# A change to a kernel

A Trainium2 kernel in raw Bass. Each change is traced through the code before it is run; then its result is given, and at the end why.

## The inputs

From the reference program:

~~~python
D_MODEL = 2048
BATCH = 1
SEQ = 256
DEPTH = 1
HEAD_DIM = 128
N_HEADS = 4
BRANCH_WIDTH = N_HEADS * HEAD_DIM
N_BRANCHES = 4
DIFF_DIM = HEAD_DIM // 2
IDX_HEADS = 16
IDX_DIM = 64
TOPK_MAX = 256
DILATED_CONFIGS = ((128, 1), (512, 4), (2048, 16))
N_BUCKETS = 32
MAX_DISTANCE = 2048
BLOCK_Q = 128
RMS_EPS = 1e-6
N_BIAS_HEADS = 3 * N_HEADS
QKV_COLS = 3 * BRANCH_WIDTH
IN_SIZES = (N_BRANCHES * BRANCH_WIDTH, N_BRANCHES * D_MODEL, QKV_COLS, IDX_HEADS * IDX_DIM,
            IDX_DIM, IDX_HEADS, QKV_COLS, N_HEADS, QKV_COLS, QKV_COLS)
IN_OFFSETS = tuple(int(o) for o in np.cumsum(IN_SIZES)[:-1])
N_IN = int(sum(IN_SIZES))
MIX_WIDTH = D_MODEL
GROUP_WIDTH = MIX_WIDTH // 4
N_HEADS_PER_MIXER = GROUP_WIDTH // HEAD_DIM
CHUNK = 128
SHORT_CONV = 3
CONFORMER_CONV = 31
POOL_WINDOWS = (2, 4, 8, 16)
POOL_GROUP = GROUP_WIDTH // len(POOL_WINDOWS)
D_FF = ((8 * D_MODEL // 3 + 255) // 256) * 256
PLE_DIM = 256
EPS = 1e-6
A_COLS = 2 * GROUP_WIDTH
def setup_inputs(seed=0):
    out = dict(first_inputs(seed))
    for name, value in second_inputs(seed + 1).items():
        if name != "x":
            out[name + "_2"] = value
    return out
def setup_inputs(seed=0):
    import zlib
    import numpy as np
    out = dict(_drawn_inputs(seed))
    spreads = {}
    factors = {'diff_lk1': 5.892,
     'diff_lq2': 6.225,
     'diff_subln_w': 3.534,
     'sgu_ln_g_2': 6.134,
     'sgu_ln_b_2': 33.152,
     'sgu_b_2': 4.474,
     'cf_conv_b_2': 5.005,
     'cf_ln_g_2': 3.726,
     'cf_ln_b_2': 8.0,
     'norm_ple_g_2': 34.9,
     'pool_scale_2': 3.158,
     'norm_ffn_g_2': 3.449}
    for name, (base, spread) in spreads.items():
        noise = np.random.default_rng([zlib.crc32(name.encode()), seed]).standard_normal(out[name].shape)
        drawn = base * np.exp(spread * noise) if base else spread * noise
        out[name] = jnp.asarray(drawn.astype(out[name].dtype))
    for name, factor in factors.items():
        out[name] = (out[name] * factor).astype(out[name].dtype)
    return out
~~~

## The kernel

This version passes the check below. Parts that the changes do not touch are left out, as marked.

~~~python
from contextlib import ExitStack
import numpy as np
import concourse.bass as bass
from concourse import mybir
F32 = mybir.dt.float32
F32R = mybir.dt.float32r
I32 = mybir.dt.int32
ACT = mybir.ActivationFunctionType
ALU = mybir.AluOpType
AX = mybir.AxisListType
NEG = -1.0e30
TAKEN = -3.0e38
EPS = 1e-6
R = 5
H = 4
AHEAD = 3
WARM = 5
CHUNK = 7
UNIT = 2048
GELU = float(0.044715 * np.sqrt(2 / np.pi))
WIDE, NARROW = slice(0, 256), slice(256, 384)
HALVES = ((0, WIDE), (1, NARROW))
def rev(ap, first, n):
    return bass.AP(ap.tensor, ap.offset + first, [list(ap.ap[0]), [-1, n]])
def rows(t, n):
    return bass.AP(t.tensor, t.offset, [[0, 128], [1, n]])
def over(ap, m):
    return ap.unsqueeze(1).to_broadcast([128, m, ap.shape[1]])
def flat(ap):
    return ap.rearrange("p a b -> p (a b)")
def c4(ap):
    return ap.rearrange("p (c t) -> p c t", c=4)
class Group:
    def __init__(self, number, name, kind, W, cols, parts, first):
        self.number, self.name, self.kind, self.W, self.cols, self.parts = number, name, kind, W, cols, parts
        self.first, self.last = first, first + len(parts) - 1
        self.by_act = kind != "T2" and name[0] in ("narrow", "qi", "v", "gate", "v2", "scc", "proj", "ple")
        self.width = {"T2": 256, "narrow": 84}.get(kind, 512)
# ... lines 39 to 45 stand in the diff
        g = Group(len(groups), name, kind, W, cols, parts, len(units))
        groups.append(g)
        for i in range(len(parts)):
            units.append((g, i))
    w_in, w_in2 = A["w_in"][0], A["w_in_2"][0]
    group(("qi", 0), "T", w_in, 11776, K16)
    for h in range(2):
        group(("qi", 1 + h), "T2", w_in, 12288 + 256 * h, K8)
    group(("narrow", 0), "narrow", w_in, None, K8)
    for i, base in enumerate((10240, 12880, 14420, 15956)):
        group(("z", i), "N", w_in, 512 * i, K16)
        group(("v", i), "N", w_in, base + 1024, K16)
        for h in range(2):
            group(("q", 2 * i + h), "T2", w_in, base + 256 * h, K8)
        for h in range(2):
            group(("k", 2 * i + h), "T2", w_in, base + 512 + 256 * h, K8)
    for f in range(4):
        for b in range(4):
            group(("gate", 4 * f + b), "N", w_in, 2048 + 2048 * b + 512 * f, K16)
            group(("branch", 4 * f + b), "N", A["w_branch"][0, b], 512 * f, [[(k, 4 * b + k) for k in range(4)]])
    for f in range(4):
        group(("out", f), "N", A["w_out"][0], 512 * f, K16)
    for h in range(2):
        group(("cf", h), "T", w_in2, (2560 + 256 * h, 3072 + 256 * h), K16)
    group(("v2", 0), "N", w_in2, 512, K16)
    for name, col in (("u2", 0), ("zd", 3584), ("scc", 2048), ("sch", 1024), ("bg", 1536)):
        group((name, 0), "T", w_in2, col, K16)
    for f in range(4):
        group(("out2", f), "N", A["w_out_2"][0], 512 * f, [K16[q] for q in MIX_ORDER])
    def down(js, turn):
        for f in range(4):
            group(("down", 4 * turn + f), "N", A["w_down_2"][0], 512 * f,
                  [[(4 * j + k, 4 * (j % 4) + k) for k in range(4)] for j in js])
    for j in range(11):
        group(("fg", j), "N", A["w_gate_2"][0], 512 * j, K16)
        if j in (4, 8):
            down(range(j - 4, j), j // 4 - 1)
        group(("fu", j), "N", A["w_up_2"][0], 512 * j, K16)
# ... lines 84 to 95 left out
def build_hybrid(nc, A, C, out, scratch):
    with ExitStack() as ctx:
# ... lines 98 to 109 left out
        YH = sb("YH", [128, 16, 256], F32R)
# ... lines 111 to 113 left out
        VC = sb("VC", [128, 93])
# ... lines 115 to 152 left out
            TM = sb("TM", [128, 1024], F32, p1)
        NM = QI[:, 0:6, :].rearrange("p a b -> p (a b)").rearrange("p (h n) -> p h n", h=4)
        MG, THG = [MG0[:, :], MG1[:, :]], [THG0[:, :], THG1[:, :]]
        with ExitStack() as p2:
            MH = sb("MH", [128, 16, 256], F32R, p2)
            ML = sb("ML", [128, 16, 256], F32R, p2)
            X = sb("X", [128, 2, 2048], F32, p2)
            FW = sb("FW", [128, 2048], F32, p2)
        with ExitStack() as p3:
            HP = sb("HP", [128, 4, 288], F32, p3)
            CA = sb("CA", [128, 4, 256], F32, p3)
            CB = sb("CB", [128, 4, 256], F32, p3)
            ST = sb("ST", [128, 3, 256], F32, p3)
            B = sb("B", [128, 4, 1024], F32, p3)
            sb("pad", [128, 1024 * 8 - 1152 - 2048 - 768 - 4096], F32, p3)
            sb("Xagain", [128, 2, 2048], F32, p3)
            B4 = sb("B4", [128, 1088], F32, p3)
            B5 = sb("B5", [128, 1088], F32, p3)
            SW = sb("SW", [128, 4, 128], F32, p3)
            PW = sb("PW", [128, 4, 128], F32, p3)
            LG = sb("LG", [128, 2, 512], F32, p3)
            SB = sb("SB", [128, 256], F32, p3)
            BS = sb("BS", [128, 512], F32, p3)
        with ExitStack() as p4:
            GA = sb("GA", [128, 1024], F32, p4)
            HB = sb("HB", [128, 2, 512], F32, p4)
            THF = sb("THF", [128, 1024], F32, p4)
            PP = sb("PP", [128, 2, 256], F32, p4)
            PH = sb("PH", [128, 2, 256], F32R, p4)
            PL = sb("PL", [128, 2, 256], F32R, p4)
            sb("pad4", [128, 8192 - 3072 - 1536], F32, p4)
            sb("Xlast", [128, 2, 2048], F32, p4)
            PJ = sb("PJ", [128, 2, 2048], F32, p4)
        with ExitStack() as p5:
            FG = sb("FG", [128, 2048], F32, p5)
        OH, LQ, G, JQ = LB, SC[:, 0:256], PB, KI[:, 0:128]
        P1 = B5[:, :].rearrange("p (c n) -> p c n", c=4)
        P2 = B[:, 1:3, :].rearrange("p a b -> p (a b)")[:, 0:1088].rearrange("p (c n) -> p c n", c=4)
        PA = B4[:, :].rearrange("p (c n) -> p c n", c=4)
        SCt = B4[:, 0:1040].rearrange("p (c n) -> p c n", c=4)
        SQ = PW[:, 0:2, :].rearrange("p g d -> p (g d)")
        psA = ctx.enter_context(nc.psum_tensor("psA", [128, 2, 1024], F32))
        psB = ctx.enter_context(nc.psum_tensor("psB", [128, 2, 1024], F32))
        L = [psB[:, 0, 0:384], psB[:, 0, 512:896]]
        L4 = L + [psB[:, 1, 0:384], psB[:, 1, 512:896]]
        PT = psB[:, 1, 0:384]
        OB = psB[:, 1, 512:768]
        JK = psB[:, 0, 0:512]
        quads = [c4(x) for x in (psA[:, 0, :], psA[:, 1, :], psB[:, 0, :], psB[:, 1, :])]
        SPREAD = psB[:, 1, 0:64].rearrange("p (t c) -> p t c", t=2)
        FB, ssp, NW, rx, w0 = small(4), small(4), small(16), small(2), small(2)
        rh, rw, rq, rd, rback = small(2), small(2), small(2), small(2), small(2)
        SUB, lam, pr, s2 = small(1), small(1), small(2), small(2)
        WI, FF, m8 = small(32), small(8), small(16)
        ex, ls, cq = small(8), small(8), small(8)
        nm, sm, ri = small(16), small(16), small(16)
        ssd, rsd, wd = small(8), small(8), small(8)
        ss1, ss2, ss3, ss4, ss5 = small(8), small(8), small(8), small(8), small(9)
        r1, sr, v2, w2_, rr_, hr2, r2h, hr3, r5 = [small(2) for _ in range(9)]
        gm, gv, gy, gw = small(8), small(8), small(8), small(8)
        FC = small(64)
        WI2 = WI.rearrange("p (t c) -> p t c", t=2)
        ls2 = ls.rearrange("p (t c) -> p t c", t=2)
        raw_landed = [sem(f"raw_landed{i}") for i in range(R)]
        hi_made, lo_made, unit_done = sem("hi_made"), sem("lo_made"), sem("unit_done")
        first_landed = [sem(f"first_landed{i}") for i in range(4)]
        first_high, first_low = sem("first_high"), sem("first_low")
        bank_act, bank_dve, crossed = sem("bank_act"), sem("bank_dve"), sem("crossed")
        act_step, dve_step = sem("act_step"), sem("dve_step")
        x_landed = [sem(f"x_landed{i}") for i in range(4)]
        id_landed, vr_landed, rb_landed, oh_landed, fc_landed = [sem(n + "_landed") for n in ("id", "vr", "rb", "oh", "fc")]
        rb_filled, zeros_made, squares_made, rx_made = sem("rb_filled"), sem("zeros_made"), sem("squares_made"), sem("rx_made")
        rd_made, rx_spread, rx_copied, ki_made = sem("rd_made"), sem("rx_spread"), sem("rx_copied"), sem("ki_made")
        nw_turned, nw_made, x_turned, xh_made, xl_made = [sem(n) for n in ("nw_turned", "nw_made", "x_turned", "xh_made", "xl_made")]
        vec_turned, vec_made, sub_made = sem("vec_turned"), sem("vec_made"), sem("sub_made")
        bias_dotted, bias_made, bias_out, bt_landed = [sem(n) for n in ("bias_dotted", "bias_made", "bias_out", "bt_landed")]
        z_tanh = sem("z_tanh")
        spread_done, wi_made, ff_made = sem("spread_done"), sem("wi_made"), sem("ff_made")
        lam_dot, lam_exp = sem("lam_dot"), sem("lam_exp")
        index_dotted, relu_made, index_added = sem("index_dotted"), sem("relu_made"), sem("index_added")
        softlog_made, ls_made, cum_dotted, cq_made = [sem(n) for n in ("softlog_made", "ls_made", "cum_dotted", "cq_made")]
# ... lines 234 to 242 left out
        srd_made, sb_dotted, sb_made = sem("srd_made"), sem("sb_dotted"), sem("sb_made")
        ln_landed, bs_landed, pw_landed, sw_landed = [sem(n + "_landed") for n in ("ln", "bs", "pw", "sw")]
        sw_turned, sw_made = sem("sw_turned"), sem("sw_made")
        cf_tanh, conv_taps, cm_dotted, cm_made, ca_centered, cv_squared = [sem(n) for n in (
            "cf_tanh", "conv_taps", "cm_dotted", "cm_made", "ca_centered", "cv_squared")]
        var_dotted, ca_normed, cn_tanh, cn_made = [sem(n) for n in ("var_dotted", "ca_normed", "cn_tanh", "cn_made")]
        gelu_sq, gelu_in, gelu_th = sem("gelu_sq"), sem("gelu_in"), sem("gelu_th")
        sgu_mean, sgu_sq, sgu_scale, sgu_norm, sgu_v_made = [sem(n) for n in (
            "sgu_mean", "sgu_sq", "sgu_scale", "sgu_norm", "sgu_v_made")]
        spatial_dotted, sgu_made, pool_ready, pool_dotted = [sem(n) for n in (
            "spatial_dotted", "sgu_made", "pool_ready", "pool_dotted")]
        mix_high, mix_low, short_taps = sem("mix_high"), sem("mix_low"), sem("short_taps")
        ffn_scales, p_landed, p_turned, ph_made, pt_made = [sem(n) for n in (
            "ffn_scales", "p_landed", "p_turned", "ph_made", "pt_made")]
        fg_tanh, ple_scale, ple_tanh, ple_sum, fg_landed = [sem(n) for n in (
            "fg_tanh", "ple_scale", "ple_tanh", "ple_sum", "fg_landed")]
        half_done, r5_made, scaled_act, scaled_dve, out_stored = [sem(n) for n in (
            "half_done", "r5_made", "scaled_act", "scaled_dve", "out_stored")]
        groups, units = plan(A)
        n_units = len(units)
        named = {g.name: g for g in groups}
        landed, total_landed = [], [0] * R
        for u, (g, _) in enumerate(units):
            total_landed[u % R] += 0 if u == 0 else 32 if g.kind == "narrow" or not isinstance(g.cols, (int, type(None))) else 16
            landed.append(total_landed[u % R])
        def freed(name):
            return named[name].freed
        def done(name):
            return named[name].last + 1
        def bank(g):
            return psA[:, g.number % 2, :]
        def sums(g):
            ps = bank(g).rearrange("p (c a t) -> p c a t", c=2, a=2)
            return ps[:, :, 0, :], ps[:, :, 1, :]
        def halves(g):
            name, n = g.name
            dst, n = (QI, n + 1) if name == "qi" else ({"q": QT, "k": KT}[name], n % 2)
            return dst[:, 2 * n:2 * n + 2, :]
        MERGED, FIRST, SECOND, HIDDEN, THIRD = 4, 8, 12, 16, 27
        HEADS = {13 + 2 * n: range(4 * n, 4 * n + 4) for n in range(4)}
# ... lines 283 to 289 stand in the diff
        TURN2 = {208 + 4 * f: f for f in range(4)}
        TURN3 = {347 + 3 * f: f for f in range(4)}
        TURNH = {named[("fu", j)].last + 2: j for j in range(11)}
        TAPS = [(j, c) for j in range(31) for c in range(2)]
        CONV = {177 + 9 * h + i: (h, TAPS[2 + CHUNK * i if i else 0:2 + CHUNK * i + CHUNK]) for h in range(2) for i in range(9)}
        LAST = ((0, 0, 512), (1, 0, 256), (1, 256, 256))
        LASTP = (bank(groups[-1])[:, 0:512], bank(groups[-1])[:, 512:768], psB[:, 1, 0:256])
        KINDS = ("dsa", "fox", "diff", "dil")
        JOB0, HEAD0 = (0, 4, 8, 16), (0, 4, 8, 12)
        def jobs(b):
            return [(h, c) for h in range(4) for c in range(2)] if b == 2 else [(h, 0) for h in range(4)]
        def turn_of(b, i):
            if b == 2:
                return ((i - 3) // 2, 2) if i in (3, 5, 7, 9) else None
            return (i - 1, (i - 1) % 2) if 1 <= i <= 4 else None
        def value_of(b, i):
            if b == 2:
                return (i - 4) // 2 if i in (4, 6, 8, 10) else None
            return i - 2 if 2 <= i <= 5 else None
        def heads_before(b, h):
            return {0: 0, 1: 4, 3: 8}[b] + h
        def vec(name):
            return A[name].rearrange("a (r c) -> (a r) c", c=128)
        def cols(f):
            return X[:, :, 512 * f:512 * f + 512]
        def scale_cols(gcol, f):
            return [VC[:, gcol + 4 * f + k:gcol + 4 * f + k + 1] for k in range(4)]
        outv = out[0].rearrange("(t p) n -> p t n", p=128)
        xv = A["x"][0].rearrange("(t p) n -> p t n", p=128)
        def sync_program(e):
            def input_half(c):
                for t in range(2):
                    s = slice(1024 * c, 1024 * c + 1024)
                    e.dma_start(X0[:, t, s], A["x"][0, 128 * t:128 * t + 128, s]).then_inc(x_landed[2 * t + c], 16)
            input_half(0)
            w = A["w_in"][0].rearrange("(k p) n -> p k n", p=128)
            for k in range(4):
                e.dma_start(raw[0][:, 512 * k:512 * k + 512], w[:, k, 11776:12288]).then_inc(first_landed[k], 16)
# ... lines 328 to 351 left out
        def gpsimd_program(e):
# ... lines 353 to 384 left out
            e.dma_start(PW[:, :, :], A["pool_w_2"][0].rearrange("g c d -> c g d")).then_inc(pw_landed, 16)
# ... lines 386 to 391 left out
        def tensor_program(e):
# ... lines 393 to 396 left out
            def operand(name):
                if name in ("branch", "out2", "down"):
                    return YH, YL
# ... lines 400 to 494 left out
            def flip(src, pair):
                ps = c4(psB[:, pair, :])
# ... lines 497 to 632 left out
            def spatial():
                ps, z2 = c4(psB[:, 1, :]), B[:, 0, :].rearrange("p (t n) -> p t n", t=2)
# ... lines 635 to 637 left out
                for h in range(4):
                    for t in range(2):
                        o = ps[:, h, 128 * t:128 * t + 128]
                        x = e.matmul(o, z2[:, t, 128 * h:128 * h + 128], SW[:, h, :], start=True, stop=True)
                x.then_inc(spatial_dotted, 1)
            def channel_sum(dst, src, counted):
                for c in range(4):
                    x = e.matmul(dst, ONE, src[:, c, :], start=c == 0, stop=c == 3)
                x.then_inc(counted, 1)
            def side(u):
                if u == 1:
                    turn_x(1)
                if u == 6:
                    vectors()
                    e.wait_ge(rd_made, 1)
                    e.wait_ge(xl_made, 3)
                    e.matmul(psB[:, 0, 0:256], ONE, RD[:, :], start=True, stop=True).then_inc(rx_spread, 1)
                if u == 7:
                    biases()
                if u == 12:
                    spread()
                if u in HEADS:
                    index_heads(HEADS[u][0] // 4)
                if u == 26:
                    forget_sums()
                if u in FORGET:
                    forget_head(FORGET[u])
                if u in ATTEND:
                    attend(*ATTEND[u])
                if u in ATTENDED:
                    attended(ATTENDED[u])
                if u in MERGE:
                    merge(MERGE[u])
                if u in TURN1:
                    e.wait_ge(h_made, TURN1[u] + 1)
                    turn_h(FIRST + TURN1[u], TURN1[u])
                if u == 172:
                    e.wait_ge(srd_made, 1)
                    e.wait_ge(ss2_made, 4)
                    e.matmul(psB[:, 0, 0:256], ONE, ST[:, 0, :], start=True, stop=True).then_inc(sb_dotted, 1)
                if u == 175:
                    e.wait_ge(sw_landed, 16)
                    e.wait_ge(sb_made, 1)
# ... lines 681 to 687 stand in the diff
                if u == 198:
                    ps, w4 = c4(psB[:, 1, :]), c4(B[:, 3, :])
                    e.wait_ge(pool_ready, 1)
                    e.wait_ge(pw_landed, 16)
                    e.wait_ge(sgu_made, 1)
# ... lines 693 to 699 stand in the diff
                    e.wait_ge(bank_dve, freed(("out2", TURN2[u])))
                    turn_h(SECOND + TURN2[u], TURN2[u])
                if u == 221:
                    ps = psB[:, 0, 0:512].rearrange("p (k t) -> p k t", k=2)
                    e.wait_ge(p_landed, 16)
                    e.wait_ge(ss3_made, 4)
                    for k in range(2):
                        for t in range(2):
                            x = e.transpose(ps[:, k, 128 * t:128 * t + 128], PP[:, t, 128 * k:128 * k + 128], ID[:, :])
                    x.then_inc(p_turned, 1)
                if u in TURNH:
                    j = TURNH[u]
                    e.wait_ge(bank_dve, freed(("fu", j)))
                    e.wait_ge(flip_low, HIDDEN + j)
                    flip(lambda t, k: HB[:, t, 128 * k:128 * k + 128], 1)
                if u in TURN3:
                    e.wait_ge(bank_dve, freed(("down", 8 + TURN3[u])))
                    turn_h(THIRD + TURN3[u], TURN3[u])
            e.wait_ge(zeros_made, 1)
            for _ in range(WARM):
                e.matmul(psA[:, 0, 0:256], QI[:, 0, 0:128], QI[:, 0, :], start=True, stop=True)
            e.wait_ge(id_landed, 32)
            e.transpose(psB[:, 1, 1008:1024], VN[:, :], ID[0:16, 0:16]).then_inc(nw_turned, 1)
            turn_x(0)
            for _ in range(4):
                e.matmul(psB[:, 0, 0:256], QI[:, 0, 0:128], QI[:, 0, :], start=True, stop=True)
            for u in range(n_units - 4):
                side(u)
                unit(u)
                if u == 193:
                    spatial()
            last_group()
        def scalar_program(e):
            steps = [0]
            def finish(x):
                steps[0] += 1
                x.then_inc(act_step, 1)
                e.wait_ge(act_step, steps[0])
            def split(u):
# ... lines 739 to 743 left out
                e.activation(hi[u % H][:, 0:m], raw[u % R][:, 0:m], ACT.Copy).then_inc(hi_made, 1)
            def first_split():
                for k in range(4):
                    s = slice(512 * k, 512 * k + 512)
                    e.wait_ge(first_landed[k], 16)
                    e.activation(hi[0][:, s], raw[0][:, s], ACT.Copy).then_inc(first_high if k < 3 else hi_made, 1)
            def high(n, dst, pair, scale):
                ps = c4(psB[:, pair, :])
                e.wait_ge(flip_turned, n + 1)
                if isinstance(scale, float):
                    e.activation(dst, ps, ACT.Copy, scale=scale).then_inc(flip_high, 1)
                else:
                    for k in range(4):
                        x = e.activation(dst[:, k, :], ps[:, k, :], ACT.Copy, scale=scale[k])
# ... lines 758 to 772 left out
            def turn_x(f):
                e.wait_ge(x_turned, f + 1)
                for k in range(4):
                    c = 4 * f + k
                    e.activation(XH[:, c, :], quads[f][:, k, :], ACT.Copy, scale=NW[:, c:c + 1]).then_inc(xh_made, 1)
            def attend(b, i, u):
                h = value_of(b, i)
                if h is not None and b == 2:
# ... lines 781 to 784 left out
                    for t in range(2):
                        ob = OB[:, 128 * t:128 * t + 128]
                        e.activation(YN[:, t, hs], ob, ACT.Copy)
# ... lines 788 to 791 left out
                if turn:
# ... lines 793 to 797 left out
                    e.activation(PS[:, h % 2, :], PT, ACT.Copy).then_inc(probs_copied, 1)
# ... lines 799 to 826 left out
            def part_high(src, block, scale):
                e.activation(YH[:, 4 * block:4 * block + 4, :], src, ACT.Copy, scale=scale).then_inc(mix_high, 1)
            def side(u):
                if u in EARLY:
# ... lines 831 to 839 left out
                if u == 6:
                    e.wait_ge(vec_turned, 1)
                    e.activation(VC[:, :], psB[:, 1, 0:93], ACT.Copy)
                    e.activation(CW[:, :], psB[:, 1, 512:636], ACT.Copy, scale=0.5).then_inc(vec_made, 1)
                    e.wait_ge(rx_spread, 1)
                    e.activation(RX[:, :], psB[:, 0, 0:256], ACT.Copy).then_inc(rx_copied, 1)
                if u == 7:
                    e.wait_ge(bias_dotted, 1)
                    e.activation(G[0:8, 0, :], psB[0:8, 0, 0:384], ACT.Copy)
                    e.activation(G[0:4, 1, :], psB[0:4, 0, 512:896], ACT.Copy).then_inc(bias_made, 1)
                if u == 12:
                    e.wait_ge(spread_done, 1)
                    e.activation(KI[64:128, :], psB[64:128, 0, 0:256], ACT.Copy)
                    e.wait_ge(rx_made, 1)
                    e.activation(WI2[:, 0, :], SPREAD[:, 0, 0:16], ACT.Copy, scale=rw[:, 0:1])
                    e.activation(WI2[:, 1, :], SPREAD[:, 1, 0:16], ACT.Copy, scale=rw[:, 1:2]).then_inc(wi_made, 1)
# ... lines 856 to 868 left out
                if u == 26:
                    e.wait_ge(cum_dotted, 1)
                    e.activation(cq, OB[:, 0:8], ACT.Copy).then_inc(cq_made, 1)
                if u in ATTEND:
                    attend(*ATTEND[u], u)
                if u in ATTENDED:
# ... lines 875 to 877 left out
                    high(b, YH[:, 4 * b:4 * b + 4, :], 0, [SUB] * 4 if b == 2 else 0.5)
                if u in MERGE:
                    f = MERGE[u]
                    high(MERGED + f, MH[:, 4 * f:4 * f + 4, :], 1, 0.5)
                if u in TURN1:
                    f = TURN1[u]
                    high(FIRST + f, XH[:, 4 * f:4 * f + 4, :], 1, scale_cols(16, f))
                if u == 172:
                    e.wait_ge(sb_dotted, 1)
                    e.activation(SB[:, :], psB[:, 0, 0:256], ACT.Copy).then_inc(sb_made, 1)
                if u in (176, 185):
                    h = (176, 185).index(u)
                    cs = slice(2 * h, 2 * h + 2)
                    e.wait_ge(bank_dve, freed(("cf", h)))
                    e.activation(CB[:, cs, :], CB[:, cs, :], ACT.Tanh, scale=0.5).then_inc(cf_tanh, 1)
                if u == 182:
                    e.wait_ge(bank_act, freed(("v2", 0)))
                    e.wait_ge(sw_turned, 1)
                    gelu_inner(B[:, 0, :], B[:, 1, :])
                if u == 184:
                    gelu_outer(B[:, 1, :], 1)
                if u in (185, 186):
                    e.wait_ge(sgu_mean, 1)
                    for g in range(4 * (u - 185), 4 * (u - 185) + 4):
                        x = e.activation(t8[:, g, :], z8[:, g, :], ACT.Square, bias=gm[:, g:g + 1], accum_out=gv[:, g:g + 1])
                    if u == 186:
                        x.then_inc(sgu_sq, 1)
                if u in (188, 189):
                    e.wait_ge(sgu_scale, 1)
                    for g in range(4 * (u - 188), 4 * (u - 188) + 4):
                        x = e.activation(z8[:, g, :], z8[:, g, :], ACT.Identity, scale=gy[:, g:g + 1], bias=gm[:, g:g + 1])
                    if u == 189:
                        x.then_inc(sgu_norm, 1)
                if u == 191:
                    e.wait_ge(bank_dve, freed(("u2", 0)))
                    gelu_inner(B[:, 3, :], B[:, 2, :])
                if u == 193:
                    gelu_outer(B[:, 2, :], 2)
# ... lines 916 to 940 stand in the diff
                if u == 221:
                    e.wait_ge(p_turned, 1)
                    e.activation(PH[:, :, :], psB[:, 0, 0:512].rearrange("p (k t) -> p k t", k=2), ACT.Copy).then_inc(ph_made, 1)
                if u in TURNH:
                    j = TURNH[u]
                    high(HIDDEN + j, YH[:, 4 * (j % 4):4 * (j % 4) + 4, :], 1, 1.0)
                if u in TURN3:
                    f = TURN3[u]
                    high(THIRD + f, XH[:, 4 * f:4 * f + 4, :], 1, scale_cols(48, f))
            def post(g):
                name, n = g.name
                ps = bank(g)
                def take(dst):
                    e.wait_ge(unit_done, g.last + 1)
                    e.activation(dst, ps, ACT.Copy).then_inc(bank_act, 1)
                if name == "narrow":
                    e.wait_ge(unit_done, g.last + 1)
                    e.activation(KI[0:84, :], ps[0:84, 0:256], ACT.Copy).then_inc(bank_act, 1)
                elif g.kind == "T2":
                    b = n // 2
                    if name in ("q", "k") and b:
                        e.wait_ge(logits_dotted, JOB0[b])
                    e.wait_ge(unit_done, g.last + 1)
                    e.activation(halves(g), sums(g)[1], ACT.Copy).then_inc(crossed, 1)
                elif name == "qi":
                    take(flat(QI[:, 4 * n:4 * n + 4, :]))
                elif name == "z":
                    z = Z2[:, n % 2, :, :].rearrange("p t n -> p (t n)")
                    if n >= 2:
                        e.wait_ge(flip_low, n - 1)
                    e.wait_ge(unit_done, g.last + 1)
                    e.wait_ge(rx_made, 1)
                    e.activation(z[:, 0:512], ps[:, 0:512], ACT.Tanh, scale=rh[:, 0:1])
                    e.activation(z[:, 512:1024], ps[:, 512:1024], ACT.Tanh, scale=rh[:, 1:2]).then_inc(z_tanh, 1)
                elif name == "v":
                    if n >= 2:
                        e.wait_ge(values_dotted, HEAD0[n - 2] + 4)
                    e.wait_ge(unit_done, g.last + 1)
                    e.activation(V2[:, n % 2, 0, :], ps[:, 0:512], ACT.Copy, scale=rx[:, 0:1])
                    e.activation(V2[:, n % 2, 1, :], ps[:, 512:1024], ACT.Copy, scale=rx[:, 1:2]).then_inc(bank_act, 1)
# ... lines 981 to 994 left out
                elif name == "v2":
                    e.wait_ge(unit_done, g.last + 1)
                    e.wait_ge(srd_made, 1)
                    e.activation(B[:, 0, 0:512], ps[:, 0:512], ACT.Copy, scale=sr[:, 0:1])
                    e.activation(B[:, 0, 512:1024], ps[:, 512:1024], ACT.Copy, scale=sr[:, 1:2]).then_inc(bank_act, 1)
# ... lines 1000 to 1002 left out
                elif name == "bg":
                    e.wait_ge(bank_dve, g.freed)
                    part_high(c4(B[:, 3, :]), 1, 1.0)
# ... lines 1006 to 1018 left out
                elif name == "proj":
                    e.wait_ge(unit_done, g.last + 1)
                    e.activation(PJ[:, :, 512 * n:512 * n + 512], ps.rearrange("p (t n) -> p t n", t=2), ACT.Copy).then_inc(bank_act, 1)
# ... lines 1022 to 1038 left out
            e.activation(NW, psB[:, 1, 1008:1024], ACT.Copy).then_inc(nw_made, 1)
# ... lines 1040 to 1044 left out
            for u in range(n_units):
                side(u)
                if 0 < u < n_units - AHEAD and u not in ATTEND and u not in EARLY:
# ... lines 1048 to 1052 left out
            for m, (t, c, n) in enumerate(LAST):
# ... lines 1054 to 1063 left out
                for f in range(2):
                    fs = slice(512 * f, 512 * f + 512)
                    e.activation(PJ[:, t, fs], PJ[:, t, fs], ACT.Copy, scale=r5[:, t:t + 1]).then_inc(scaled_act, 1)
# ... lines 1067 to 1070 left out
        def vector_program(e):
# ... lines 1072 to 1106 left out
            def low(n, dst, dstH, pair, scale):
                ps, dH = c4(psB[:, pair, :]), dstH.bitcast(F32)
# ... lines 1109 to 1275 left out
            def conv_start(h):
                cs = slice(2 * h, 2 * h + 2)
                e.wait_ge(cf_tanh, h + 1)
                finish(e.scalar_tensor_tensor(out=HP[:, cs, 30:286], in0=CB[:, cs, :], scalar=1.0, in1=CA[:, cs, :],
                                              op0=ALU.add, op1=ALU.mult))
            taps = [0]
            def conv_tap(c, j):
                if taps[0] >= 2:
                    e.wait_ge(conv_taps, taps[0] - 1)
                if j == 0:
                    x = e.tensor_scalar(CA[:, c, :], HP[:, c, 0:256], CW[:, c:c + 1], VC[:, 64 + c:65 + c], ALU.mult, ALU.add)
                else:
                    x = e.scalar_tensor_tensor(out=CA[:, c, :], in0=HP[:, c, j:j + 256], scalar=CW[:, 4 * j + c:4 * j + c + 1],
                                               in1=CA[:, c, :], op0=ALU.mult, op1=ALU.add)
# ... lines 1290 to 1297 left out
            def part_low(src, block, scale, n):
                e.wait_ge(mix_high, n)
                e.scalar_tensor_tensor(out=YL[:, 4 * block:4 * block + 4, :], in0=src, scalar=scale,
                                       in1=YH[:, 4 * block:4 * block + 4, :].bitcast(F32), op0=ALU.mult,
                                       op1=ALU.subtract).then_inc(mix_low, 1)
# ... lines 1303 to 1308 left out
            def pool_means():
                w4 = c4(B[:, 3, :])
                finish(e.tensor_tensor(P1[:, 2:4, 16:272], P2[:, 2:4, 16:272], P2[:, 2:4, 12:268], ALU.add))
                finish(e.tensor_tensor(P2[:, 3, 16:272], P1[:, 3, 16:272], P1[:, 3, 8:264], ALU.add))
                e.wait_ge(fc_landed, 16)
                e.wait_ge(mix_high, 1)
                for g, (S, n) in enumerate(((P1, 2), (P2, 4), (P1, 8), (P2, 16))):
                    finish(e.tensor_tensor(S[:, g, 16:32], S[:, g, 16:32], FC[:, 16 * g:16 * g + 16], ALU.mult))
                    x = e.scalar_tensor_tensor(out=w4[:, g, :], in0=S[:, g, 16:272], scalar=1.0 / n, in1=PA[:, g, 16:272],
                                               op0=ALU.mult, op1=ALU.subtract)
                x.then_inc(pool_ready, 1)
            def side(u):
# ... lines 1321 to 1328 left out
                if u == 6:
                    e.wait_ge(vec_made, 1)
                    e.tensor_scalar(SUB, VC[:, 80:81], 0.4, None, ALU.mult).then_inc(sub_made, 1)
# ... lines 1332 to 1363 left out
                if u in ATTENDED:
# ... lines 1365 to 1368 left out
                    low(b, YL[:, bs, :], YH[:, bs, :], 0, [SUB] * 4 if b == 2 else 0.5)
                if u in MERGE:
                    f = MERGE[u]
                    low(MERGED + f, ML[:, 4 * f:4 * f + 4, :], MH[:, 4 * f:4 * f + 4, :], 1, 0.5)
                if u == 170:
                    mix_scales()
                if u == 172:
                    e.memset(HP[:, :, 0:30], 0.0)
                if u in TURN1:
                    f = TURN1[u]
                    low(FIRST + f, XL[:, 4 * f:4 * f + 4, :], XH[:, 4 * f:4 * f + 4, :], 1, scale_cols(16, f))
                if u == 175:
                    e.wait_ge(sw_turned, 1)
                    e.tensor_tensor(SW[:, :, :], psB[:, 0, 0:512].rearrange("p (h s) -> p h s", h=4),
                                    over(TR[:, 0:128], 4), ALU.mult).then_inc(sw_made, 1)
                if u == 176:
                    conv_start(0)
                if u in CONV:
                    h, some = CONV[u]
                    for j, c in some:
                        conv_tap(2 * h + c, j)
                    if u == 185:
                        conv_start(1)
                if u == 183:
                    gelu_poly(B[:, 0, :], B[:, 1, :], 1)
                if u == 185:
                    gelu_end(B[:, 0, :], B[:, 1, :], 1)
                    finish(e.tensor_reduce(gm, B[:, 0, :].rearrange("p (g d) -> p g d", g=8), AX.X, ALU.add))
                    e.tensor_scalar(gm, gm, -1.0 / 128, None, ALU.mult).then_inc(sgu_mean, 1)
                if u == 187:
                    e.wait_ge(sgu_sq, 1)
                    finish(e.tensor_scalar(gv, gv, 0.25 / 128, EPS, ALU.mult, ALU.add))
                    rsqrt(gv, gy, gw)
                    finish(e.tensor_scalar(gy, gy, 0.5, None, ALU.mult))
                    e.tensor_tensor(gm, gm, gy, ALU.mult).then_inc(sgu_scale, 1)
                if u == 190:
                    e.wait_ge(sgu_norm, 1)
                    e.wait_ge(ln_landed, 32)
                    finish(e.tensor_tensor(z2, z2, over(LG[:, 0, :], 2), ALU.mult))
                    e.tensor_tensor(z2, z2, over(LG[:, 1, :], 2), ALU.add).then_inc(sgu_v_made, 1)
                if u == 192:
# ... lines 1410 to 1427 stand in the diff
                    e.wait_ge(bank_dve, freed(("sch", 0)))
                    finish(e.tensor_tensor(SCt[:, :, 2:258], SCt[:, :, 2:258], over(SQ, 4), ALU.mult))
# ... lines 1430 to 1435 stand in the diff
                            e.wait_ge(short_taps, 4 * j - 3 + c)
# ... lines 1437 to 1454 stand in the diff
                if u == 218:
                    e.wait_ge(ss3_made, 4)
                    row_sums(ss3, v2)
                    mean_eps(v2, 2048)
                    rsqrt(v2, rr_, w2_)
                    finish(e.tensor_scalar(hr2, rr_, 0.5, None, ALU.mult))
                    e.tensor_tensor(r2h, hr2, rr_, ALU.mult).then_inc(ffn_scales, 1)
                if u == 221:
                    e.wait_ge(ph_made, 1)
                    e.tensor_tensor(PL[:, :, :], psB[:, 0, 0:512].rearrange("p (k t) -> p k t", k=2), PH[:, :, :].bitcast(F32),
                                    ALU.subtract).then_inc(pt_made, 1)
                if u in TURNH:
                    j = TURNH[u]
                    js = slice(4 * (j % 4), 4 * (j % 4) + 4)
                    low(HIDDEN + j, YL[:, js, :], YH[:, js, :], 1, 1.0)
                if u in TURN3:
                    f = TURN3[u]
                    low(THIRD + f, XL[:, 4 * f:4 * f + 4, :], XH[:, 4 * f:4 * f + 4, :], 1, scale_cols(48, f))
                if u == 354:
                    e.wait_ge(ss4_made, 4)
                    row_sums(ss4, v2)
                    mean_eps(v2, 2048)
                    rsqrt(v2, hr3, w2_)
                    e.tensor_scalar(hr3, hr3, 0.5, None, ALU.mult).then_inc(ple_scale, 1)
            def post(g):
                name, n = g.name
                ps = bank(g)
                if name == "z":
                    z = Z2[:, n % 2, :, :].rearrange("p t n -> p (t n)")
                    e.wait_ge(z_tanh, n + 1)
                    e.scalar_tensor_tensor(out=z, in0=z, scalar=1.0, in1=ps, op0=ALU.add, op1=ALU.mult).then_inc(bank_dve, 1)
                elif g.kind == "T2":
                    dst = halves(g)
                    e.wait_ge(crossed, g.crossed)
                    x = e.tensor_tensor(dst, sums(g)[0], dst, ALU.add)
                    if name == "k":
                        finish(x)
# ... lines 1492 to 1514 left out
                elif name == "cf":
# ... lines 1516 to 1518 left out
                    e.tensor_tensor(CA[:, cs, :], c4(ps)[:, 0:2, :], over(SB[:, :], 2), ALU.mult)
                    e.tensor_tensor(CB[:, cs, :], c4(ps)[:, 2:4, :], over(SB[:, :], 2), ALU.mult).then_inc(bank_dve, 1)
                elif name == "u2":
                    e.wait_ge(unit_done, g.last + 1)
                    e.tensor_tensor(c4(B[:, 3, :]), c4(ps), over(SB[:, :], 4), ALU.mult).then_inc(bank_dve, 1)
                elif name == "zd":
                    e.memset(PA[:, :, 0:16], 0.0)
                    e.wait_ge(unit_done, g.last + 1)
                    e.tensor_tensor(PA[:, :, 16:272], c4(ps), over(SB[:, :], 4), ALU.mult).then_inc(bank_dve, 1)
                elif name == "scc":
# ... lines 1529 to 1532 left out
                    e.tensor_tensor(t4[:, :, 0, :], ps[:, :, 0, :], c4(BS[:, :]), ALU.add)
                    finish(e.tensor_tensor(t4[:, :, 1, :], ps[:, :, 1, :], c4(BS[:, :]), ALU.add))
                    e.tensor_tensor(B[:, 3, :], B[:, 3, :], B[:, 2, :], ALU.mult).then_inc(sgu_made, 1)
                elif name == "sch":
# ... lines 1537 to 1539 left out
                    e.tensor_tensor(SCt[:, :, 2:258], c4(ps), c4(B[:, 0, :]), ALU.mult).then_inc(bank_dve, 1)
                elif name == "bg":
                    t = c4(B[:, 3, :])
                    e.wait_ge(unit_done, g.last + 1)
                    e.tensor_tensor(t, c4(ps), c4(B[:, 2, :]), ALU.mult).then_inc(bank_dve, 1)
                    part_low(t, 1, 1.0, 4)
# ... lines 1546 to 1678 left out
~~~

## The check

Each version is built for the chip and then run in the instruction-level simulator with its race detector on. The run must end, and the outputs must be finite and agree with the reference within bounds. A version can fail by a data race, a semaphore race, a deadlock, NaN or inf, wrong values, a read of memory that it has not written, or a refusal by the build. The simulator fills memory that was never written with NaN and refuses most reads of bytes that still belong to an earlier tile.

## Change 1, to the kernel above

~~~diff
--- before.py
+++ after.py
@@ -39,7 +39,7 @@
         self.freed = self.crossed = 0
 K16 = [[(4 * q + k, 4 * q + k) for k in range(4)] for q in range(4)]
 K8 = [[(8 * q + k, 8 * q + k) for k in range(8)] for q in range(2)]
-MIX_ORDER = (0, 3, 2, 1)
+MIX_ORDER = (0, 2, 3, 1)
 def plan(A):
     groups, units = [], []
     def group(name, kind, W, cols, parts):
@@ -283,7 +283,7 @@
         TOPK = {21 + n: (2 * n, 2 * n + 1) for n in range(4)}
         FORGET = {27 + h: h for h in range(4)}
         ATTEND = {s + i: (b, i) for b, s, n in ((0, 32, 6), (1, 43, 6), (2, 59, 11), (3, 75, 6)) for i in range(n)}
-        EARLY = (196, 199, 200)
+        EARLY = (195, 198, 199)
         ATTENDED = {38: 0, 49: 1, 72: 2, 81: 3}
         MERGE = {95 + 20 * f: f for f in range(4)}
         TURN1 = {160 + 4 * f: f for f in range(4)}
@@ -681,7 +681,7 @@
                     for h in range(4):
                         x = e.transpose(psB[:, 0, 128 * h:128 * h + 128], B[:, 1, 128 * h:128 * h + 128], ID[:, :])
                     x.then_inc(sw_turned, 1)
-                if u == 196:
+                if u == 195:
                     e.wait_ge(conv_taps, 124)
                     e.wait_ge(sw_made, 1)
                     channel_sum(psB[:, 0, 0:256], CA, cm_dotted)
@@ -693,7 +693,7 @@
                     for g in range(4):
                         x = e.matmul(ps[:, g, :], PW[:, g, :], w4[:, g, :], start=True, stop=True)
                     x.then_inc(pool_dotted, 1)
-                if u == 198:
+                if u == 197:
                     e.wait_ge(cv_squared, 1)
                     channel_sum(psB[:, 0, 512:768], CB, var_dotted)
                 if u in TURN2:
@@ -916,25 +916,24 @@
                 if u == 194:
                     e.wait_ge(sgu_made, 1)
                     part_high(c4(B[:, 3, :]), 0, 0.5)
-                if u == 196:
+                if u == 195:
                     e.wait_ge(cm_dotted, 1)
                     e.activation(ST[:, 0, :], psB[:, 0, 0:256], ACT.Copy, scale=1.0 / 512).then_inc(cm_made, 1)
                     e.wait_ge(ca_centered, 1)
                     e.activation(CB[:, :, :], CA[:, :, :], ACT.Square).then_inc(cv_squared, 1)
                 if u == 198:
-                    e.wait_ge(pool_dotted, 1)
-                    for g in range(4):
-                        x = e.activation(YH[:, 12 + g, :], c4(psB[:, 1, :])[:, g, :], ACT.Copy, scale=VC[:, 76 + g:77 + g])
-                    x.then_inc(mix_high, 1)
-                if u == 199:
                     e.wait_ge(ca_normed, 1)
                     for c in range(4):
                         x = e.activation(CA[:, c, :], CA[:, c, :], ACT.Identity, scale=VC[:, 68 + c:69 + c], bias=VC[:, 72 + c:73 + c])
                     finish(x)
                     e.activation(CB[:, :, :], CA[:, :, :], ACT.Tanh, scale=0.5).then_inc(cn_tanh, 1)
-                if u == 200:
+                if u == 199:
                     e.wait_ge(cn_made, 1)
                     part_high(CA[:, :, :], 2, 0.5)
+                    e.wait_ge(pool_dotted, 1)
+                    for g in range(4):
+                        x = e.activation(YH[:, 12 + g, :], c4(psB[:, 1, :])[:, g, :], ACT.Copy, scale=VC[:, 76 + g:77 + g])
+                    x.then_inc(mix_high, 1)
                 if u in TURN2:
                     f = TURN2[u]
                     high(SECOND + f, XH[:, 4 * f:4 * f + 4, :], 1, scale_cols(32, f))
@@ -1410,18 +1409,19 @@
                     gelu_poly(B[:, 3, :], B[:, 2, :], 2)
                 if u == 194:
                     part_low(c4(B[:, 3, :]), 0, 0.5, 1)
+                if u == 195:
                     pool_sums()
-                if u == 195:
-                    pool_means()
-                if u == 196:
                     e.wait_ge(cm_made, 1)
                     e.tensor_tensor(CA[:, :, :], CA[:, :, :], over(ST[:, 0, :], 4), ALU.subtract).then_inc(ca_centered, 1)
-                if u == 198:
+                if u == 196:
+                    pool_means()
+                if u == 197:
                     v_, y_, w_ = ST[:, 0, :], ST[:, 1, :], ST[:, 2, :]
                     e.wait_ge(var_dotted, 1)
                     finish(e.tensor_scalar(v_, psB[:, 0, 512:768], 1.0 / 512, EPS, ALU.mult, ALU.add))
                     rsqrt(v_, y_, w_)
                     e.tensor_tensor(CA[:, :, :], CA[:, :, :], over(y_, 4), ALU.mult).then_inc(ca_normed, 1)
+                if u == 198:
                     y = c4(B[:, 2, :])
                     e.wait_ge(sb_made, 1)
                     finish(e.tensor_tensor(SQ, SB[:, :], SB[:, :], ALU.mult))
@@ -1430,6 +1430,9 @@
                     for c in range(4):
                         e.tensor_scalar(y[:, c, :], SCt[:, c, 0:256], VC[:, 81 + c:82 + c], None, ALU.mult).then_inc(short_taps, 1)
                 if u == 199:
+                    e.wait_ge(cn_tanh, 1)
+                    e.scalar_tensor_tensor(out=CA[:, :, :], in0=CB[:, :, :], scalar=1.0, in1=CA[:, :, :], op0=ALU.add,
+                                           op1=ALU.mult).then_inc(cn_made, 1)
                     y = c4(B[:, 2, :])
                     for j in (1, 2):
                         for c in range(4):
@@ -1437,18 +1440,15 @@
                             e.scalar_tensor_tensor(out=y[:, c, :], in0=SCt[:, c, j:j + 256],
                                                    scalar=VC[:, 81 + 4 * j + c:82 + 4 * j + c], in1=y[:, c, :],
                                                    op0=ALU.mult, op1=ALU.add).then_inc(short_taps, 1)
+                    part_low(CA[:, :, :], 2, 0.5, 2)
                     e.wait_ge(short_taps, 12)
                     finish(e.tensor_tensor(y, y, over(SB[:, :], 4), ALU.mult))
                 if u == 200:
-                    e.wait_ge(cn_tanh, 1)
-                    e.scalar_tensor_tensor(out=CA[:, :, :], in0=CB[:, :, :], scalar=1.0, in1=CA[:, :, :], op0=ALU.add,
-                                           op1=ALU.mult).then_inc(cn_made, 1)
-                    e.wait_ge(mix_high, 2)
+                    e.wait_ge(mix_high, 3)
                     for g in range(4):
                         x = e.scalar_tensor_tensor(out=YL[:, 12 + g, :], in0=c4(psB[:, 1, :])[:, g, :], scalar=VC[:, 76 + g:77 + g],
                                                    in1=YH[:, 12 + g, :].bitcast(F32), op0=ALU.mult, op1=ALU.subtract)
                     x.then_inc(mix_low, 1)
-                    part_low(CA[:, :, :], 2, 0.5, 3)
                 if u in TURN2:
                     f = TURN2[u]
                     low(SECOND + f, XL[:, 4 * f:4 * f + 4, :], XH[:, 4 * f:4 * f + 4, :], 1, scale_cols(32, f))
~~~

### Trace

1. The diff, hunk by hunk.
 - `MIX_ORDER` goes from (0,3,2,1) to (0,2,3,1): the K order of the four "out2" groups, over YH/YL blocks.
 - `EARLY` goes from (196,199,200) to (195,198,199): scalar scheduling.
 - Tensor: the mean `channel_sum` moves from u 196 to 195 (psB pair 0, columns 0:256). The variance `channel_sum` moves from 198 to 197 (psB pair 0, columns 512:768). The pool matmuls stay at 198.
 - Scalar: mean and square move to 195, normalise and tanh to 198. Block 2's `part_high` moves to 199, followed by the pool's YH block 3 with `mix_high`.
 - Vector: `pool_sums` and centering at 195, `pool_means` at 196, variance at 197, short conv start at 198. `cn_made`, taps and `part_low` for block 2 with n=2 at 199, and pool low with `mix_high` 3 at 200.

2. Unit numbers. Groups before cf: qi0 4 units, qi1 and qi2 2+2, narrow 2, giving 10. Each of four branches has z 4, v 4, q 4, k 4 = 16, giving 74. The sixteen gate/branch pairs add 5 each, giving 154. Out adds 16, giving 170. Then cf0 170-173, cf1 174-177, v2 178-181, u2 182-185, zd 186-189, scc 190-193, sch 194-197, bg 198-201. out2 f0 is 202-205 and f1 206-209. TURN2 at 208 agrees with a freed out2 bank. Tensor `side(u)` precedes `unit(u)`, and `spatial()` follows unit 193.

3. Order of `mix_high` on ScalarE: u 194 block 0 makes 1, u 199 block 2 makes 2, the pool makes 3, post of bg makes 4. VectorE: block 0 waits 1, block 2 waits 2 at 199, pool waits 3 at 200, bg's `part_low(t, 1, 1.0, 4)` waits 4. `part_high` increments once and the pool loop increments on its last instruction. Each value matches its producer. `mix_low` becomes 1 = block 0, 2 = block 2, 3 = block 3, 4 = block 1, which is MIX_ORDER (0,2,3,1). The tensor wait by position in the order is left out, but both sides are permuted alike; the old order 0,3,2,1 corresponded to the old production order. K16[q] carries both the weight rows and the block, so the sum is unchanged.

4. The mean at 195: does `conv_taps` 124 arrive in time? CONV h=1 occupies 186 to 194: i=8 gives 177+9+8=194. TAPS has 62 entries; i=0 takes TAPS[0:9], then 9:16, up to i=8 with TAPS[58:65], holding 4. The last taps are issued at vector side 194. Tensor `side(195)` waits for 124, and the vector queue reaches it before its own 195 work. This holds if `conv_tap` increments once each, and the old constant 124 = 2·62 agrees.

5. Does VectorE at 194 or 195 need anything from tensor unit 195 or later? Vector 194 issues `part_low` n=1, needing `mix_high` 1, which scalar 194 issues after `sgu_made`. `sgu_made` is in scc's post on the vector queue; group 190-193 ends at 193. `spatial()` is issued after unit 193. Does scc's post run before side 194? The per-unit loop is left out, but the passing code has scalar 194 wait for `sgu_made` and vector 194 wait for `mix_high` 1, so the post must precede vector side 194. ScalarE's `EARLY` body runs earlier in side(u), on a left-out split path; its set follows the blocking sides 195, 198, 199.

6. PSUM pair 0 at 195. Columns 0:256 are in pair 0's first 2 KiB bank, 512:768 in its second. Earlier uses: sw turned at 175, with SW made long before through `sw_made`, which is still awaited. The scalar read at 195 waits `cm_dotted`. The variance matmul at 197 waits `cv_squared`; it uses a different bank from the ScalarE read, which in-order `cv_squared` also follows. A later user is ps at 221, after `ss3_made` 4. Closed: no bank is shared without an order.

7. The centering chain. Scalar 195: waits `cm_dotted`, writes ST[:,0], `cm_made`, waits `ca_centered`. Vector 195 runs `pool_sums` before waiting `cm_made`. Could `pool_sums` need something behind scalar 195? Its body is left out; its inputs include PA from zd's post, freed at 189, and P1. Formerly it ran at vector 194, before scalar 195 could matter, so its dependencies are satisfied by then. Its late placement is only a delay.

8. Does moving `pool_sums` and `pool_means` later hit an aliased buffer? P2 is B[:,1:3,:] flattened, 0:1088, thus B[:,1] and B[:,2] columns 0:64. P1 is B5. PA is B4. SCt is also B4, columns 0:1040. sch's post writes `SCt[:, :, 2:258]` from ps and c4(B[:,0]). sch ends at unit 197, so its post follows unit 197's work, at the end of vector iteration 197 or later. `pool_means` reads PA as the last operand at 196, before that on the same queue. The scalar engine does not touch B4 in these lines. So PA is still intact at 196.

9. B[:,2] is written by whom between 194 and 197? The pool uses P2 through 196. `y = c4(B[:, 2, :])` is written at 198. scc's vector post at 193 reads B[:,2] and t4 (probably B[:,2] as the second GELU or gate) before `sgu_made`, finished in order before 195. ScalarE's scc take is in a left-out post; scc is `by_act`, its target presumably B[:,0], which sch multiplies. B[:,1]: the SGU's t8 finished at 186. Nothing printed writes B[:,1:3] in 194-196.

10. B[:,3]: `w4 = c4(B[:, 3, :])` is written by `pool_means` after `mix_high` 1, which orders scalar's read of block 0. Vector's own `part_low` read at 194 is earlier on the same queue, and the `finish` waits in `pool_means` before the write cover it. Tensor 198 waits `pool_ready`, from vector 196, with no back dependency. bg's vector post overwrites B[:,3] at ~201; the matmul read must be complete. Vector 200 waits `mix_high` 3, which scalar issues after `pool_dotted`. Closed by that chain.

11. Tensor at 197 waits `cv_squared` from scalar 195; scalar needs `ca_centered` from vector 195. No cycle. But tensor side(198) issues pool matmuls after 197's `channel_sum`, and pool_means at vector 196 needs neither. Vector 197 waits `var_dotted`, available from tensor side 197 before unit 197.

12. Psum pair 1 at 198: the spatial result was read by scc's post on vector before `sgu_made`, awaited by tensor. The pool result is read by scalar at 199 (after `pool_dotted`) and by vector at 200, after `mix_high` 3, so ACT and DVE reads are ordered. The next writer is `turn_h(SECOND)` at 208; its ordering lies through out2 consumption, requiring `mix_low`. Closed by the out2 operand dependency through `bank_dve` freed out2.

13. Scalar 198 waits `ca_normed` from vector 197; then Identity into CA, `finish`, Tanh into CB, `cn_tanh`. CB was last read by the variance matmul, with `var_dotted` behind `ca_normed`. Vector 198 works on B[:,2] and SCt after `freed(("sch", 0))`. Is that value reached? sch's units end at 197; where does its post fall relative to vector side(198)? The same wait sat in the old vector 198, so its position is unchanged. `bank_dve` is the vector's own increment there, and it is met.

14. Vector 199: waits `cn_tanh`, writes CA, `cn_made`; then taps; `part_low` n=2 reads CA after waiting `mix_high` 2. Scalar 199 waits `cn_made`, reads CA, writes YH block 2, increments to 2, then waits `pool_dotted`. Does `part_low` read CA stale on the same engine? `mix_high` 2 follows `cn_made`, so CA has landed. YL block 2 is new writing, with no older reader: the out group ended before. Is YH block 2 earlier read by out? No, out uses other buffers.

15. `short_taps`: 198 makes 4; j=1, c=0 waits 4·1-3+0=1; j=2, c=3 waits 8. At the end 12. The first op on `y` in 198 writes B[:,2], formerly read by `pool_means` through P2: same queue, later; its final read reached by `finish` waits for most, and the last S=P2 read of g=3 at columns 816:1088 touches B[:,1] and B[:,2] columns 0:64. The write at 198 follows vector waits on `var_dotted`, and many `finish` waits on vector; in-order DVE completion makes a later `dve_step` cover it. Formerly the gap was similar.

16. SCt write by sch against PA's last non-finished read in `pool_means`: `x.then_inc(pool_ready)` is unawaited by vector, but vector 197's `rsqrt` and `finish` calls follow it before sch's post at 197. Closed.

17. Scalar `EARLY` and deadlock by splits. Scalar side 195 blocks on vector 195, which needs `pool_sums` and the `cm_made` that scalar 195 raises first. Tensor side 195 needs nothing of later splits. Scalar 198 blocks on vector 197, which needs tensor side 197, reached after unit 196; with splits in hand for AHEAD=3, that is available. Scalar 199 blocks on `pool_dotted` from tensor side 198, after unit 197, also available. Tensor side 198 waits `sgu_made` and `pool_ready`, both earlier. No cycle in the printed lines.

18. Weighing: new constants are consistent, and weight blocks follow the block order. The riskiest new access is `pool_means` at 196 reading PA while SCt shares B4; vector 197's `finish` calls before sch's post close it. The left-out tensor `mix_low` waits and `EARLY` body leave slight doubt. The forecast is a pass.

Verdict before the run: it passes the check (chance of passing: 80 in 100).

### Result

The version failed with a data race.

~~~text
RaceCondition: Single-core race (core 0)
WRITE(PW) without proper synchronization with prior op READ(PW) which is PE instruction #6060, but this WRITE is only synchronized with PE instructions through #6058.
Prior Instruction I-11883 :  PE Matmult out=[dt.float32@psB_set+1280:[[2048, 128], [1, 256]]] in=[dt.float32@B_set+3328:[[4096, 128], [1, 256]], dt.float32@PW_set+128:[[512, 128], [1, 128]]] start_tensor_calc=True stop_tensor_calc=True tile_size=(128, 128) tile_position=(0, 0) 
Current Instruction I-4433 : DVE TensorTensor wait:S[sb_made]>=1 out=[dt.float32@PW_set:[[512, 128], [1, 256]]] in=[dt.float32@SB_set:[[256, 128], [1, 256]], dt.float32@SB_set:[[256, 128], [1, 256]]] op=AluOpType.mult  update:S[dve_step]++1
~~~

## Trying a fix

VectorE's write in `finish(e.tensor_tensor(SQ, ...))`, I-4433, has no order after PE #6060, which reads `PW_set+128`: the pool matmul with g=1. `SQ` is `PW[:, 0:2, :]` flattened, 256 columns, so it overwrites the weights of g=0 and g=1. The current instruction waits only for `sb_made`; earlier waits cover PE through #6058. Before the change, tensor `side(198)` issued the pool matmuls and then the variance `channel_sum`, so VectorE's `var_dotted` wait covered both. The change moved that sum to 197, ahead of the pool matmuls, and this cover went. VectorE must wait for `pool_dotted`, which the g=3 matmul raises. Placing the wait directly before the write keeps the new schedule. The other overlay, `w4` in `B[:, 3, :]`, is covered by `mix_high` 3 before bg's write.

~~~diff
--- before.py
+++ after.py
@@ -1425,4 +1425,5 @@
                     y = c4(B[:, 2, :])
                     e.wait_ge(sb_made, 1)
+                    e.wait_ge(pool_dotted, 1)
                     finish(e.tensor_tensor(SQ, SB[:, :], SB[:, :], ALU.mult))
                     e.wait_ge(bank_dve, freed(("sch", 0)))
~~~

`pool_dotted` reaches 1 only after all four pool matmuls, so the wait orders both reads of the overlaid half of `PW` before the write. No count changes. The pool matmuls need `pool_ready` from vector 196, `pw_landed` and `sgu_made`, none behind the new wait, so no cycle shows; the old vector 198 also waited on tensor 198. The remaining doubt lies in left-out split and operand code, where a hidden race could remain. A pass is likely. Chance of passing: 86 in 100.

The patched version passed the check.

The run confirms the missing order: with VectorE waiting for `pool_dotted` before it writes `SQ`, the check passes, though the patched version was not run on a chip. The patch cures the fault. It holds the `SQ` multiply, and the VectorE work queued behind it, until the pool matmuls are over; every move of the change stays. That the left-out split code adds no cycle was a guess before the run, and the run found no deadlock.

## Why change 1 failed

Matmuls complete in program order, as the Trainium skill's TensorE page says, so a count raised by one vouches for those issued before it and for none issued after it. Before the change, `var_dotted` was raised after the pool matmuls and protected `PW` from the `SQ` write. A chip could be harmed too: the skill's architecture page calls unsynchronised access a real hazard, and overwritten weights would spoil the pool.

The trace in hindsight. No step visited `SQ`. Step 13 says "Vector 198 works on B[:,2] and SCt" and omits the `SQ` write, which is issued before the operations on both. Step 15 checks the same stretch for `y` only, against VectorE's own earlier reads. Step 10 follows the pool matmuls' operand `w4` but not their other operand, `PW`. Its own remark, "with no back dependency", was the clue: nothing told VectorE at 198 that those matmuls were over.

It was assumed that moving the variance sum changed only its own data. The alias line for `SQ`, the reads `PW[:, g, :]`, and the old order of the two `u == 198` tensor blocks were all printed. Together they show that `var_dotted` carried a second guarantee.

Step 18 accordingly named the wrong riskiest access: `pool_means` reading `PA` is ordered, whereas the `SQ` write was not. Step 9's targets for scc are marked as presumptions and decide nothing; its last sentence holds only for other writers, since `pool_means` itself writes `P2` there at 196. Step 14 is wrong that YL block 2 has no older reader: `operand` gives `YH` and `YL` to the branch groups too, and those of b = 2 read block 2. They end by unit 153, so no harm follows.

To carry over. When a change moves a semaphore's increment earlier on an engine's queue, list the instructions that it used to follow and no longer does. For each of their inputs, aliases included, check which later writer relied on that wait, and for an input in PSUM which later reader on another engine did; for each output, check the later readers as well as the writers. Where no other order covers such an access, add one.
